# Retuned interleaving of the next projection with the delta-rule recurrence and the attention loop, across all engines

A Trainium2 kernel in raw Bass, reviewed for correctness before it was run.

## The reference

~~~python
import jax, jax.numpy as jnp
from jax import lax
import numpy as np
D_MODEL = 1024
BATCH = 1
SEQ = 1024
DEPTH = 2
N_MIXERS = 2
EPS = 1e-6
A_HEADS = 8
A_HEAD_DIM = D_MODEL // A_HEADS
A_KEY_DIM = A_HEADS * A_HEAD_DIM
A_VAL_DIM = A_HEADS * A_HEAD_DIM
A_QKV_DIM = 2 * A_KEY_DIM + A_VAL_DIM
A_IN_DIM = A_QKV_DIM + A_VAL_DIM + 2 * A_HEADS
CONV_WIDTH = 4
CHUNK = 64
B_HEADS = 8
B_HEAD_DIM = D_MODEL // B_HEADS
B_WIDTH = B_HEADS * B_HEAD_DIM
B_IN_DIM = 4 * B_WIDTH
Q_BLOCK = 128
N_A_LAYERS = (DEPTH + 1) // 2
N_B_LAYERS = DEPTH // 2
kernel_name = 'hybrid_gated_deltanet_stick_breaking'
def rmsnorm(x, w):
    xf = x.astype(jnp.float32)
    y = xf * lax.rsqrt(jnp.mean(xf * xf, axis=-1, keepdims=True) + EPS) * w.astype(jnp.float32)
    return y.astype(x.dtype)
def l2norm(x):
    xf = x.astype(jnp.float32)
    return xf * lax.rsqrt(jnp.sum(xf * xf, axis=-1, keepdims=True) + EPS)
def causal_depthwise_conv(x, w):
    K, C = w.shape
    return lax.conv_general_dilated(
        x, w[:, None, :].astype(x.dtype), window_strides=(1,), padding=[(K - 1, 0)],
        dimension_numbers=('NWC', 'WIO', 'NWC'), feature_group_count=C)
def chunk_gated_delta_rule(q, k, v, g, beta):
    Bsz, T, H, Dk = q.shape
    Dv = v.shape[-1]
    N = T // CHUNK
    def to_chunks(a):
        a = a.reshape((Bsz, N, CHUNK, H) + a.shape[3:])
        return jnp.moveaxis(a, 3, 2)
    q, k, v, g, beta = map(to_chunks, (q, k, v, g, beta))
    g = jnp.cumsum(g, axis=-1)
    idx = jnp.arange(CHUNK)
    causal = idx[:, None] >= idx[None, :]
    strict = idx[:, None] > idx[None, :]
    decay = jnp.exp(jnp.where(causal, g[..., :, None] - g[..., None, :], -jnp.inf))
    kb = k * beta[..., None]
    vb = v * beta[..., None]
    lower = jnp.where(strict, jnp.einsum('bnhik,bnhjk->bnhij', kb, k) * decay, 0.0)
    tri = lower + jnp.eye(CHUNK, dtype=jnp.float32)
    rhs = jnp.concatenate([vb, kb * jnp.exp(g)[..., None]], axis=-1)
    sol = lax.linalg.triangular_solve(tri, rhs, left_side=True, lower=True)
    u = sol[..., :Dv]
    w = sol[..., Dv:]
    attn_intra = jnp.einsum('bnhik,bnhjk->bnhij', q, k) * decay
    q_g = q * jnp.exp(g)[..., None]
    k_tail = k * jnp.exp(g[..., -1:] - g)[..., None]
    g_last = jnp.exp(g[..., -1])
    xs = tuple(jnp.moveaxis(a, 1, 0) for a in (u, w, attn_intra, q_g, k_tail, g_last))
    def step(S, inp):
        u_i, w_i, a_i, qg_i, kt_i, gl_i = inp
        v_new = u_i - jnp.einsum('bhck,bhkv->bhcv', w_i, S)
        o_i = jnp.einsum('bhck,bhkv->bhcv', qg_i, S) + jnp.einsum('bhij,bhjv->bhiv', a_i, v_new)
        S = S * gl_i[..., None, None] + jnp.einsum('bhck,bhcv->bhkv', kt_i, v_new)
        return S, o_i
    S0 = jnp.zeros((Bsz, H, Dk, Dv), jnp.float32)
    _, o = lax.scan(step, S0, xs)
    return o.transpose(1, 0, 3, 2, 4).reshape(Bsz, T, H, Dv)
def gated_deltanet_branch(h, w_in, conv_w, a_log, dt_bias, o_norm, w_out):
    Bsz, T, _ = h.shape
    proj = h @ w_in
    qkv, z, b_logit, a_logit = jnp.split(
        proj, [A_QKV_DIM, A_QKV_DIM + A_VAL_DIM, A_QKV_DIM + A_VAL_DIM + A_HEADS], axis=-1)
    qkv = jax.nn.silu(causal_depthwise_conv(qkv, conv_w))
    q, k, v = jnp.split(qkv, [A_KEY_DIM, 2 * A_KEY_DIM], axis=-1)
    q = l2norm(q.reshape(Bsz, T, A_HEADS, A_HEAD_DIM)) * (A_HEAD_DIM ** -0.5)
    k = l2norm(k.reshape(Bsz, T, A_HEADS, A_HEAD_DIM))
    v = v.reshape(Bsz, T, A_HEADS, A_HEAD_DIM).astype(jnp.float32)
    beta = jax.nn.sigmoid(b_logit.astype(jnp.float32))
    g = -jnp.exp(a_log.astype(jnp.float32)) * jax.nn.softplus(
        a_logit.astype(jnp.float32) + dt_bias.astype(jnp.float32))
    o = chunk_gated_delta_rule(q, k, v, g, beta)
    o = rmsnorm(o, o_norm) * jax.nn.silu(z.reshape(Bsz, T, A_HEADS, A_HEAD_DIM).astype(jnp.float32))
    return o.reshape(Bsz, T, A_VAL_DIM).astype(h.dtype) @ w_out
def stick_breaking_branch(h, w_in, w_out):
    Bsz, T, _ = h.shape
    proj = h @ w_in
    q, k, v, gate = jnp.split(proj, 4, axis=-1)
    def heads(t):
        return t.reshape(Bsz, T, B_HEADS, B_HEAD_DIM).transpose(0, 2, 1, 3)
    q, k, v = heads(q), heads(k), heads(v)
    nb = T // Q_BLOCK
    q_blocks = q.reshape(Bsz, B_HEADS, nb, Q_BLOCK, B_HEAD_DIM).transpose(2, 0, 1, 3, 4)
    key_pos = jnp.arange(T)
    scale = B_HEAD_DIM ** -0.5
    def block(args):
        q_blk, start = args
        qpos = start + jnp.arange(Q_BLOCK)
        mask = key_pos[None, :] < qpos[:, None]
        z = jnp.einsum('bhqd,bhsd->bhqs', q_blk, k).astype(jnp.float32) * scale
        log_1m = jnp.where(mask, jax.nn.log_sigmoid(-z), 0.0)
        tail = lax.cumsum(log_1m, axis=3, reverse=True) - log_1m
        A = jnp.where(mask, jnp.exp(jax.nn.log_sigmoid(z) + tail), 0.0)
        return jnp.einsum('bhqs,bhsd->bhqd', A.astype(v.dtype), v)
    o = lax.map(block, (q_blocks, jnp.arange(nb) * Q_BLOCK))
    o = o.transpose(1, 0, 3, 2, 4).reshape(Bsz, T, B_WIDTH)
    return (o * jax.nn.silu(gate)) @ w_out
def setup_inputs(seed: int = 0) -> dict:
    key = jax.random.key(seed)
    ks = jax.random.split(key, 14)
    f32 = jnp.float32
    x = jax.random.normal(ks[0], (BATCH, SEQ, D_MODEL), f32)
    norm_w = 1.0 + 0.02 * jax.random.normal(ks[1], (DEPTH, D_MODEL), f32)
    a_w_in = jax.random.normal(ks[2], (N_A_LAYERS, D_MODEL, A_IN_DIM), f32) * D_MODEL ** -0.5
    a_conv_w = jax.random.normal(ks[3], (N_A_LAYERS, CONV_WIDTH, A_QKV_DIM), f32) * CONV_WIDTH ** -0.5
    a_a_log = jnp.log(jax.random.uniform(ks[4], (N_A_LAYERS, A_HEADS), f32, 1.0, 16.0))
    dt = jnp.exp(jax.random.uniform(ks[5], (N_A_LAYERS, A_HEADS), f32, np.log(1e-3), np.log(1e-1)))
    a_dt_bias = dt + jnp.log(-jnp.expm1(-dt))
    a_o_norm = 1.0 + 0.02 * jax.random.normal(ks[6], (N_A_LAYERS, A_HEAD_DIM), f32)
    a_w_out = jax.random.normal(ks[7], (N_A_LAYERS, A_VAL_DIM, D_MODEL), f32) * A_VAL_DIM ** -0.5
    b_w_in = jax.random.normal(ks[8], (N_B_LAYERS, D_MODEL, B_IN_DIM), f32) * D_MODEL ** -0.5
    b_w_out = jax.random.normal(ks[9], (N_B_LAYERS, B_WIDTH, D_MODEL), f32) * B_WIDTH ** -0.5
    final_norm_w = 1.0 + 0.02 * jax.random.normal(ks[10], (D_MODEL,), f32)
    return {'x': x, 'norm_w': norm_w, 'a_w_in': a_w_in, 'a_conv_w': a_conv_w, 'a_a_log': a_a_log,
            'a_dt_bias': a_dt_bias, 'a_o_norm': a_o_norm, 'a_w_out': a_w_out,
            'b_w_in': b_w_in, 'b_w_out': b_w_out, 'final_norm_w': final_norm_w}
def reference(x, norm_w, a_w_in, a_conv_w, a_a_log, a_dt_bias, a_o_norm, a_w_out, b_w_in, b_w_out, final_norm_w):
    h = x
    for i in range(DEPTH):
        u = rmsnorm(h, norm_w[i])
        j = i // N_MIXERS
        if i % N_MIXERS == 0:
            h = h + gated_deltanet_branch(u, a_w_in[j], a_conv_w[j], a_a_log[j], a_dt_bias[j],
                                          a_o_norm[j], a_w_out[j])
        else:
            h = h + stick_breaking_branch(u, b_w_in[j], b_w_out[j])
    return rmsnorm(h, final_norm_w)
_drawn_inputs = setup_inputs
def setup_inputs(seed=0):
    import zlib
    import numpy as np
    out = dict(_drawn_inputs(seed))
    spreads = {}
    factors = {}
    for name, (base, spread) in spreads.items():
        noise = np.random.default_rng([zlib.crc32(name.encode()), seed]).standard_normal(out[name].shape)
        drawn = base * np.exp(spread * noise) if base else spread * noise
        out[name] = __import__('jax').numpy.asarray(drawn.astype(out[name].dtype))
    for name, factor in factors.items():
        out[name] = (out[name] * factor).astype(out[name].dtype)
    return out
~~~

## The kernel before

This version passed the check below.

Parts that the change does not touch are left out, as marked.

~~~python
from contextlib import ExitStack
from math import log
import concourse.bass as bass
from concourse import mybir
ALU = mybir.AluOpType
ACT = mybir.ActivationFunctionType
F32 = mybir.dt.float32
F32R = mybir.dt.float32r
P = 128
D = 1024
T = 1024
KB = D // P
NC = T // P
H = 8
HALF = 512
MMS = 3 * KB
EPS = 1e-6
LEVELS = 7
BIG = 1e30
LN_EXP = "natural_log_exp_and_others"
PREP_GAPS = (40, 10, 12, 12, 10)
INV_GAPS = (2, 2, 1) * 5 + (2, 2)
REC_GAPS = (2, 4, 3) * 7 + (2, 4, 2)
B_GAPS = (18, 20)
ATT_GAPS = (10, 2, 7, 4, 3, 2, 7, 4, 3, 2, 7, 4, 3, 2, 7, 4, 3, 2, 7, 0, 3, 2, 6, 0, 3, 2, 6, 0, 3, 2, 6, 0)
class Signal:
    def __init__(self, handle, per, credit=0):
        self.handle, self.per, self.credit = handle, per, credit
    def wait(self, eng, rnd, n):
        eng.wait_ge(self.handle, (rnd + self.credit) * self.per + n)
def build(nc, x, norm_w, a_w_in, a_conv_w, a_a_log, a_dt_bias, a_o_norm, a_w_out,
          b_w_in, b_w_out, final_norm_w, out):
    V, A, G, PE = nc.vector, nc.scalar, nc.gpsimd, nc.tensor
    resid = nc.dram_tensor("resid", (2, KB, P, T), F32).ap()
    x_v = x.rearrange("a (n p) d -> (a p) n d", p=P)
    out_v = out.rearrange("a (n p) d -> n (a p) d", p=P)
    wa_v = a_w_in[0].rearrange("(k p) n -> p k n", p=P)
    wao_v = a_w_out[0].rearrange("(k p) n -> p k n", p=P)
    wb_v = b_w_in[0].rearrange("(k p) n -> p k n", p=P)
    wbo_v = b_w_out[0].rearrange("(k p) n -> p k n", p=P)
    with ExitStack() as ctx:
        def sb(name, shape, dt=F32, stack=ctx):
            return stack.enter_context(nc.sbuf_tensor(name, shape, dt))
        def sem(name):
            return ctx.enter_context(nc.semaphore(name))
        psum = ctx.enter_context(nc.psum_tensor("psum", [P, 8, HALF], F32))
# ... lines 47 to 60 left out
        NORM_COL, ONORM_COL = 96, 120
# ... lines 62 to 75 left out
        after = sd("after", [P, P])
        level = sd("level", [P, LEVELS, P])
        graw = sd("graw", [P, H, NC])
        gates = sd("gates", [P, H, 4, NC])
# ... lines 80 to 170 left out
        tok_done = sig("tok_done", 4)
        lb_done = [sig(f"lb_done{g}", LEVELS) for g in range(2)]
        t0_done = [sig(f"t0_done{g}", 1) for g in range(2)]
        inv_mm = [sig(f"inv_mm{g}", 18) for g in range(2)]
# ... lines 175 to 206 left out
        av_ready = sig("av_ready", 12)
        bo_done = sig("bo_done", 2, 1)
        block = ctx.enter_context(nc.Block())
        engines = 5
# ... lines 211 to 214 left out
        OUT_A, IN_B, OUT_B = H, H + 2, 2 * H + 2
        LAST = 4 * (OUT_B + 2)
        GATES = (-1, 3)
        B_COLS = (0, D, 3 * D, 2 * D)
# ... lines 219 to 233 left out
        def products(q, b, first, last, u_round=None, by_k=False, frees=False):
            for m in range(first, last):
                if by_k:
                    k, half, part = m // 6, m % 6 // 3, m % 3
                else:
                    half, k, part = m // MMS, m % MMS // 3, m % 3
                if m == 0:
# ... lines 241 to 253 left out
            for b in range(4):
                lo, hi = max(first - 2 * MMS * b, 0), min(last - 2 * MMS * b, 2 * MMS)
                if lo < hi:
                    products(q, b, lo, hi)
        class Fill:
            def __init__(self, run, unit):
                self.run, self.unit, self.done = run, unit, 0
            def to(self, products_before):
                while self.run is not None and self.done + self.unit <= products_before:
                    self.run(self.done // self.unit)
                    self.done += self.unit
        QUAD = 4 * 2 * MMS
        def positions(start, gaps):
            return [start + sum(gaps[:n]) for n in range(len(gaps) + 1)]
        AT_SUMS, AT_ARGS, AT_GRAM, AT_TOK, AT_T0, *_ = positions(PREP_GAPS[0], PREP_GAPS[1:])
        AT_INV = positions(AT_T0, INV_GAPS)[1:]
        AT_REC = positions(AT_INV[-1], REC_GAPS)
        TAP_INV = {l: (l - 1,) for l in range(1, 5)}
        TAP_REC = {n: t for n, t in enumerate(((4,), (5,), (6,), (7,), (), (8,), (9,), (10, 11)))}
        AT_VT, AT_SC1 = B_GAPS[0], B_GAPS[0] + B_GAPS[1]
        ATT = positions(AT_SC1, ATT_GAPS)[1:]
        ATT_SC, ATT_TR, ATT_AV, ATT_AV1 = (ATT[n::4] for n in range(4))
        Q_BLOCKS = list(range(NC - 1, -1, -1))
        GROUPS = [(s, g) for s in range(NC) for g in range((Q_BLOCKS[s] + 4) // 4)]
        def half_of(tensor, half):
            return tensor[:, 4 * half:4 * half + 4, :]
        def bank(n, blocks=4):
            return psum[:, n, 0:blocks * P].rearrange("p (a b) -> p a b", a=blocks)
        def banks(n):
            return psum[:, n:n + 2, :].rearrange("p a b -> p (a b)")
        gate_bank = banks(2).rearrange("p (n c) -> p n c", n=NC)
        CONSTS_A = 8 + 3 * LEVELS
        GATE_RAW = 5
        @block.sync
        def _(sp):
            sp.wait_ge(consts_d, 1)
# ... lines 290 to 319 left out
            for cb in range(KB):
# ... lines 321 to 324 left out
                if n < KB:
                    load_w(sp, OUT_A, n, wao_v[:, :, n * P:(n + 1) * P])
                else:
                    load_w(sp, IN_B, n - KB, wb_v[:, :, B_COLS[n - KB]:B_COLS[n - KB] + P])
                if cb >= 1:
# ... lines 330 to 359 left out
        def _(pool):
# ... lines 361 to 386 left out
            n += 2
            for l in range(LEVELS):
                size = 1 << l
                view = level[:, l, :].rearrange("p (a b c) -> p a b c", b=2, c=size)
# ... lines 391 to 396 left out
            def decay_sums(h):
                log_decay = graw[:, h, :].unsqueeze(2).broadcast_to((P, NC, P)) if isinstance(h, int) else \
                    graw[:, bass.ds(h, 1), :].rearrange("p a n -> p (a n)").unsqueeze(2).broadcast_to((P, NC, P))
                if not isinstance(h, int) or h > 0:
# ... lines 401 to 404 left out
            def head(h, follow):
                fill = Fill(None if not follow else lambda e: e % 2 == 1 and split_next(e // 2), MMS)
                def split_next(b):
                    nb = b + 2
                    split_lo(h + (1 + nb // 4), nb % 4)
                def level_mask(l, g):
                    if l == 0:
                        gram_done.wait(pool, h, 4 if g else 2)
                    else:
                        inv_mm[g].wait(pool, h, 1 if l == 1 else 3 * (l - 1) - 1)
                        if l == 1:
                            t0_done[g].wait(pool, h, 1)
                    G.tensor_tensor(Lb[:, g], half_of(dec, g),
                                    level[:, l:l + 1, :].broadcast_to((P, 4, P)), ALU.mult
                                    ).then_inc(lb_done[g].handle, 1)
                fill.to(AT_ARGS)
                dec_ready.wait(pool, h, 2)
                G.tensor_tensor(decT[:, :, :], decT[:, :, :],
                                upto[:, :].unsqueeze(1).broadcast_to((P, NC, P)), ALU.mult
                                ).then_inc(dec_mask.handle, 1)
                cur_done.wait(pool, h, 1)
                G.tensor_tensor(dec[:, :, :], dec[:, :, :],
                                cur[:, 0, :].unsqueeze(2).broadcast_to((P, NC, P)), ALU.mult
                                ).then_inc(dec_mask.handle, 1)
                fill.to(AT_TOK)
                for g in range(2):
                    level_mask(0, g)
                for l in range(1, LEVELS):
                    fill.to(AT_T0 if l == 1 else AT_INV[3 * l - 4])
                    for g in range(2):
                        level_mask(l, g)
                for n in range(NC):
                    fill.to(AT_REC[3 * n + 1])
                    if n == 1 and follow:
                        decay_sums(h + 1)
                fill.to(QUAD)
            split_lo(0, 1)
            split_lo(0, 2)
            pool.wait_ge(gate_dve, GATE_RAW)
            decay_sums(0)
            for b in range(1, 4):
                split_lo((b + 2) // 4, (b + 2) % 4)
            with pool.Fori(0, H - 1) as h:
                head(h, True)
            head(H - 1, False)
            arrive(pool)
# ... lines 451 to 479 left out
        def _(act):
            def square(rnd, cb):
                if cb >= 3:
                    acc_done.wait(act, rnd, cb - 2)
                A.activation(acc[:, :] if cb == 0 else sq[:, cb % 2], xT[:, cb, :], ACT.Square
                             ).then_inc(sq_done.handle, 1)
            def u_upper(rnd, cb):
# ... lines 487 to 502 left out
            def transposed(cb):
                if cb % 2 == 0:
# ... lines 505 to 508 left out
                    act.wait_ge(xt_act, cb + 2)
                else:
                    act.wait_ge(xt_dve, cb + 1)
            act.wait_ge(cols_done, 1)
# ... lines 513 to 530 left out
            def silu_a(nh):
                first = isinstance(nh, int) and nh == 0
                convs.wait(act, nh, 8)
                for n, s in enumerate((1, 0)):
                    A.activation(conv[:, s], conv[:, s], ACT.Silu).then_inc(silus.handle, 1)
                if not first:
                    vn_ready.wait(act, nh - 1, 8)
                for n, s in enumerate((1, 0)):
                    silus.wait(act, nh, n + 1)
                    A.activation(sq_kq[n], conv[:, s], ACT.Square).then_inc(sq_ready.handle, 1)
# ... lines 541 to 566 left out
            def head(h, follow):
                fill = Fill(None if not follow else lambda e: split_a(h + 1, e), MMS)
                fill.to(AT_SUMS)
                for n in range(2):
                    sums_ready.wait(act, h, n + 1)
                    A.activation(rs_kq[n], banks(2 + 2 * n), ACT.Ln, bias=eps_d[:, 0:1]).then_inc(ln_done.handle, 1)
                for n in range(2):
                    ln_done.wait(act, h, n + 1)
                    A.activation(rs_kq[n], rs_kq[n], ACT.Exp, scale=-0.5,
                                 bias=(0.0, q_scale[:, 0:1])[n]).then_inc(rs_ready.handle, 1)
                fill.to(AT_ARGS)
                for n, (dst, bk) in enumerate(((flat(decT), 6), (flat(dec), 2), (eg, 4))):
                    args_ready.wait(act, h, n + 1)
                    A.activation(dst, banks(bk), ACT.Exp).then_inc(dec_ready.handle, 1)
                fill.to(AT_T0)
                for g in range(2):
                    inv_mm[g].wait(act, h, 1)
                    A.activation(half_of(invT, g), bank(2 + 2 * g), ACT.Copy).then_inc(inv_ev[g].handle, 1)
                for l in range(1, LEVELS):
                    fill.to(AT_INV[3 * l - 3])
                    for g in range(2):
                        inv_mm[g].wait(act, h, 3 * l - 1)
                        A.activation(Xs[:, g], bank(2 + 2 * g), ACT.Copy).then_inc(inv_ev[g].handle, 1)
                    if l < LEVELS - 1:
                        fill.to(AT_INV[3 * l - 2])
                        for g in range(2):
                            inv_mm[g].wait(act, h, 3 * l + 1)
                            A.activation(inv[:, g], bank(2 + 2 * g), ACT.Copy).then_inc(inv_ev[g].handle, 1)
                    if not follow:
                        output_upper(OUT_A, l - 1)
                for n in range(NC):
                    fill.to(AT_REC[3 * n + 2])
                    vn_ready.wait(act, h, n + 1)
                    A.activation(v_new[:, :], psum[:, 3, 0:P], ACT.Copy).then_inc(vn_done.handle, 1)
                    fill.to(AT_REC[3 * n + 3])
                    if n % 4 == 3:
                        o_ready.wait(act, h, n // 4 + 1)
                        A.activation(o_sq(n // 4), psum[:, 4 + n // 4], ACT.Square).then_inc(osq_done.handle, 1)
                    if n == NC - 1:
                        fill.to(QUAD)
                    if n == 0 and not follow:
                        output_upper(OUT_A, LEVELS - 1)
                    if n in (5, NC - 1):
                        half = n // 4 if n == NC - 1 else 0
                        osum_ready.wait(act, h, half + 1)
                        A.activation(o_rs(half), psum[:, 7], ACT.Ln, bias=eps_d[:, 0:1], scale=1.0 / P
                                     ).then_inc(oln_done.handle, 1)
                        oln_done.wait(act, h, half + 1)
                        A.activation(o_rs(half), o_rs(half), ACT.Exp, scale=-0.5).then_inc(ors_ready.handle, 1)
                if follow:
                    silu_a(h + 1)
            with act.Fori(0, H - 1) as h:
                head(h, True)
            head(H - 1, False)
            arrive(act)
            all_arrived(act, 2)
            output_upper(OUT_A, H - 1)
            def out_block(cb):
                act.wait_ge(proj_taken, number(OUT_A, cb) * 2 + 2)
                split_hi(OUT_A + (cb + 2) // 4 if cb + 2 < KB else IN_B, (cb + 2) % 4)
                if cb == KB - 1:
                    u_upper(1, cb)
                square(1, cb)
            for cb in range(KB - 1):
                out_block(cb)
            for k in range(KB - 1):
                act.wait_ge(u_free, k + 1)
# ... lines 634 to 638 left out
            def take_b(nh, e):
                b, half = e // 2, e % 2
                if half == 0 and not (isinstance(nh, int) and nh == 0):
                    if b < 2:
                        bqk_done.wait(act, nh - 1, b + 1)
                    elif b == 2:
                        bg_done.wait(act, nh - 1, 1)
                    else:
                        vt_ready.wait(act, nh - 1, 2)
                take(nh + IN_B, b, half, b_raw[:, b, half * HALF:(half + 1) * HALF])
# ... lines 649 to 652 left out
            def attend(h, follow):
                fill = Fill(None if not follow else lambda e: take_b(h + 1, e), MMS)
                gn_done.wait(act, h, 1)
                bo_done.wait(act, h - 1, 2)
                A.activation(b_g[:, :], b_raw[:, 2], ACT.Silu).then_inc(bg_done.handle, 1)
                A.preload_act_table_set(LN_EXP)
                def softplus(s):
                    w, slot, bk = (Q_BLOCKS[s] + 1) * P, s % 2, 2 + 2 * (s % 2)
                    mask_done.wait(act, h, s + 1)
                    A.activation(soft[:, slot, 0:w], banks(bk)[:, 0:w], ACT.Abs).then_inc(soft_a.handle, 1)
                    soft_a.wait(act, h, s + 1)
                    A.activation(soft[:, slot, 0:w], soft[:, slot, 0:w], ACT.Exp, scale=-1.0).then_inc(soft_b.handle, 1)
                    soft_b.wait(act, h, s + 1)
                    A.activation(soft[:, slot, 0:w], soft[:, slot, 0:w], ACT.Ln, bias=1.0).then_inc(soft_c.handle, 1)
                fill.to(AT_SC1)
                softplus(0)
                for s in range(NC):
                    fill.to(ATT_SC[s])
                    if s + 1 < NC:
                        softplus(s + 1)
                    w, slot = (Q_BLOCKS[s] + 1) * P, s % 2
                    arg_done.wait(act, h, s + 1)
                    A.activation(stick[:, slot, 0:w], stick[:, slot, 0:w], ACT.Exp).then_inc(a_done.handle, 1)
                    if not follow and s < H - 1:
                        output_upper(OUT_B, s)
                fill.to(QUAD)
            with act.Fori(0, H - 1) as h:
                attend(h, True)
            attend(H - 1, False)
            arrive(act)
            all_arrived(act, 4)
            output_upper(OUT_B, H - 1)
            for cb in range(KB - 2):
                act.wait_ge(proj_taken, number(OUT_B, cb) * 2 + 2)
                split_hi(OUT_B + (cb + 2) // 4, (cb + 2) % 4)
            for n in range(NC):
                act.wait_ge(fin_ready, n + 1)
                if n >= 2:
                    act.wait_ge(fin_sum, n)
                A.activation(sq[:, 0], banks(2 + 2 * (n % 2)), ACT.Square,
                             accum_out=fin_s[:, n, 0:1]).then_inc(fin_sum, 1)
                act.wait_ge(fin_sum, n + 1)
                A.activation(fin_s[:, n, 1:2], fin_s[:, n, 0:1], ACT.Ln, bias=eps_d[:, 0:1], scale=1.0 / D
# ... lines 696 to 699 left out
        def _(dve):
# ... lines 701 to 762 left out
            def conv_tap(nh, tap_no):
                first = isinstance(nh, int) and nh == 0
                s, w = tap_no // 4, tap_no % 4
                if tap_no == 0:
                    w_src = taps[:, :, :, 0] if first else \
                        taps[:, :, :, bass.ds(nh, 1)].rearrange("p w s a -> p w (s a)")
                    V.tensor_copy(curw[:, :, :], w_src).then_inc(curw_done.handle, 1)
# ... lines 770 to 773 left out
                if w == 0:
# ... lines 775 to 777 left out
                    V.tensor_scalar(conv[:, s], tap, curw[:, w, s:s + 1], None, ALU.mult
                                    ).then_inc(convs.handle, 1)
                else:
                    convs.wait(dve, nh, tap_no)
                    V.scalar_tensor_tensor(out=conv[:, s], in0=tap, scalar=curw[:, w, s:s + 1],
                                           in1=conv[:, s], op0=ALU.mult, op1=ALU.add
                                           ).then_inc(convs.handle, 1)
            def take_a(nh, e):
                b, half = e // 2, e % 2
                if half == 0:
                    if b < 2 and not (isinstance(nh, int) and nh == 0):
                        if b == 0:
                            convs.wait(dve, nh - 1, 12)
                        else:
                            silus.wait(dve, nh - 1, 4)
                    if b >= 2:
# ... lines 794 to 804 left out
            def head(h, follow):
                fill = Fill(None if not follow else lambda e: take_a(h + 1, e), MMS)
                def taps_at(stops, n):
                    for tap_no in stops.get(n, ()):
                        if follow:
                            conv_tap(h + 1, tap_no)
                        elif tap_no < H - 1:
                            output_lower(1, tap_no)
                src = gates[:, h] if isinstance(h, int) else \
                    gates[:, bass.ds(h, 1)].rearrange("p a g n -> p (a g) n")
                dve.wait_ge(gate_dve, 6)
                dve.wait_ge(gate_act, 8)
                V.tensor_copy(cur[:, :, :], src).then_inc(cur_done.handle, 1)
                fill.to(AT_ARGS)
                for n, (dst, s) in enumerate(((kT, 1), (qT, 0))):
                    rs_ready.wait(dve, h, n + 1)
                    V.tensor_tensor(flat(dst), conv[:, s], rs_kq[n], ALU.mult).then_inc(norm_done.handle, 1)
# ... lines 822 to 824 left out
                for half in range(2):
                    for n, (dst, bk) in enumerate(((dec, (6, 2)[half]), (decT, (7, 3)[half]))):
                        gram_ready.wait(dve, h, 2 * half + n + 1)
                        V.tensor_tensor(half_of(dst, half), bank(bk), half_of(dst, half), ALU.mult
# ... lines 829 to 843 left out
                for g in range(2):
                    lb_done[g].wait(dve, h, 1)
                    V.scalar_tensor_tensor(out=inv[:, g], in0=Lb[:, g], scalar=-1.0,
                                           in1=ident[:, :].unsqueeze(1).broadcast_to((P, 4, P)),
                                           op0=ALU.mult, op1=ALU.add).then_inc(t0_done[g].handle, 1)
                for l in range(1, LEVELS):
                    fill.to(AT_INV[3 * l - 3])
                    for g in range(2):
                        inv_mm[g].wait(dve, h, 3 * l)
                        V.tensor_tensor(half_of(invT, g), half_of(invT, g), bank(3 + 2 * g), ALU.subtract
                                        ).then_inc(inv_up[g].handle, 1)
                    taps_at(TAP_INV, l)
                def norm_o(half):
                    t = slice(half * HALF, (half + 1) * HALF)
                    dst = o_all[:, h, t] if isinstance(h, int) else \
                        o_all[:, bass.ds(h, 1), t].rearrange("p a t -> p (a t)")
                    o_copied.wait(dve, h, half + 1)
                    ors_ready.wait(dve, h, half + 1)
                    V.tensor_tensor(o_nrm(half), o_nrm(half), o_rs(half), ALU.mult).then_inc(on_done.handle, 1)
                    on_done.wait(dve, h, half + 1)
                    silus.wait(dve, h, 4)
                    V.tensor_tensor(dst, o_nrm(half), z_s[:, t], ALU.mult).then_inc(og_done.handle, 1)
                for n in range(NC):
                    fill.to(AT_REC[3 * n])
                    if n == 0:
                        tok_done.wait(dve, h, 3)
                        V.tensor_copy(rhs[:, :], v_beta[:, 0, :]).then_inc(rhs_done.handle, 1)
                    else:
                        ks_ready.wait(dve, h, n)
                        if n == 4:
                            tok_done.wait(dve, h, 4)
                        V.scalar_tensor_tensor(out=rhs[:, :], in0=psum[:, 2, 0:P], scalar=cur[:, 1, n:n + 1],
                                               in1=v_beta[:, n, :], op0=ALU.mult, op1=ALU.add
                                               ).then_inc(rhs_done.handle, 1)
                    taps_at(TAP_REC, n)
                    fill.to(AT_REC[3 * n + 2])
                    if n < NC - 1:
                        su_ready.wait(dve, h, n + 1)
                        if n == 0:
                            V.tensor_copy(state[:, 1], psum[:, 6, 0:P]).then_inc(state_done.handle, 1)
                        else:
                            state_done.wait(dve, h, n)
                            V.scalar_tensor_tensor(out=state[:, (n + 1) % 2], in0=state[:, n % 2],
                                                   scalar=cur[:, 3, n:n + 1], in1=psum[:, 6, 0:P],
                                                   op0=ALU.mult, op1=ALU.add).then_inc(state_done.handle, 1)
                    if n % 4 == 3:
                        half = n // 4
                        osq_done.wait(dve, h, half + 1)
                        V.tensor_scalar(o_nrm(half), psum[:, 4 + half], cols[:, ONORM_COL:ONORM_COL + 1], None,
                                        ALU.mult).then_inc(o_copied.handle, 1)
                    if n == 5:
                        norm_o(0)
                fill.to(QUAD)
                norm_o(1)
            with dve.Fori(0, H - 1) as h:
                head(h, True)
            head(H - 1, False)
            arrive(dve)
            all_arrived(dve, 2)
            output_lower(1, H - 1)
            def add_residual(q, cb):
                back = (cb // 2 + 1) + (0 if q == OUT_A else KB // 2)
                dve.wait_ge(res_back[cb % 2], 16 * back)
                for half in range(2):
                    t = slice(half * HALF, (half + 1) * HALF)
                    dve.wait_ge(proj_ready, number(q, cb) * 2 + half + 1)
                    V.tensor_tensor(xT[:, cb, t], psum[:, half], res_in[:, cb % 2, t], ALU.add
                                    ).then_inc(proj_taken, 1)
            for cb in range(KB - 1):
                add_residual(OUT_A, cb)
            for k in range(KB - 1):
# ... lines 915 to 920 left out
            def attend(h, follow):
# ... lines 922 to 936 left out
                def copy_aT(s, group):
                    for i, (gs, g) in enumerate(GROUPS):
                        if gs != s or g != group:
                            continue
# ... lines 941 to 945 left out
                    if group == 1 and s >= 0 and s % 4 == 3:
                        half = 1 - s // 4
                        t = slice(half * HALF, (half + 1) * HALF)
                        dst = o_all[:, h, t] if isinstance(h, int) else \
                            o_all[:, bass.ds(h, 1), t].rearrange("p a t -> p (a t)")
                        av_ready.wait(dve, h, (8, 12)[s // 4])
                        bg_done.wait(dve, h, 1)
                        V.tensor_tensor(dst, psum[:, 7], b_g[:, t], ALU.mult).then_inc(bo_done.handle, 1)
                dve.wait_ge(consts, CONSTS_A + 2)
                mask(0)
# ... lines 956 to 973 left out
                for g in range(2):
                    copy_aT(NC - 1, g)
            dve.sem_inc(bo_done.handle, 2)
            dve.wait_ge(rst_done, 2)
            with dve.Fori(0, H - 1) as h:
# ... lines 979 to 993 left out
        def _(pe):
# ... lines 995 to 1039 left out
            flat_g = flat(graw)
            for i, m in enumerate((upto, after, ones)):
                PE.matmul(psum[:, 4, 64 * i:64 * i + 64], m[:, :], flat_g, start=True, stop=True
                          ).then_inc(gate_pe, 1)
            project(0, 2 * MMS, QUAD)
            def head(h, follow):
                fill = Fill(None if not follow else lambda m: project(h + 1, m, m + 1), 1)
                fill.to(AT_SUMS)
                for n in range(2):
# ... lines 1049 to 1072 left out
                silus.wait(pe, h, 3)
                for s, (src, bk) in enumerate(((flat(kT), 4), (conv[:, 2], 6))):
                    if s == 1:
                        gram_done.wait(pe, h, 2)
                    for half in range(2):
# ... lines 1078 to 1081 left out
                        mm.then_inc(tok_ready.handle, 1)
                fill.to(AT_T0)
                tok_done.wait(pe, h, 2)
                for g in range(2):
# ... lines 1086 to 1088 left out
                    mm.then_inc(inv_mm[g].handle, 1)
                for l in range(1, LEVELS):
                    for g in range(2):
                        lb_done[g].wait(pe, h, l + 1)
# ... lines 1093 to 1098 left out
                        mm.then_inc(inv_mm[g].handle, 1)
                    fill.to(AT_INV[3 * l - 3])
                    for g in range(2):
                        inv_ev[g].wait(pe, h, 2 * l)
# ... lines 1103 to 1105 left out
                        mm.then_inc(inv_mm[g].handle, 1)
                    fill.to(AT_INV[3 * l - 2])
                    if l < LEVELS - 1:
                        for g in range(2):
                            inv_up[g].wait(pe, h, l)
# ... lines 1111 to 1113 left out
                            mm.then_inc(inv_mm[g].handle, 1)
                        fill.to(AT_INV[3 * l - 1])
                for g in range(2):
                    inv_up[g].wait(pe, h, LEVELS - 1)
                tok_done.wait(pe, h, 4)
                for n in range(NC):
                    if n > 0:
                        state_done.wait(pe, h, n)
                        PE.matmul(psum[:, 2, 0:P], kT[:, n, :], state[:, n % 2], start=True, stop=True
                                  ).then_inc(ks_ready.handle, 1)
                    fill.to(AT_REC[3 * n + 1])
                    rhs_done.wait(pe, h, n + 1)
                    PE.matmul(psum[:, 3, 0:P], invT[:, n, :], rhs[:, :], start=True, stop=True
                              ).then_inc(vn_ready.handle, 1)
                    half, t = n // 4, slice(n % 4 * P, (n % 4 + 1) * P)
                    if n > 0:
                        PE.matmul(psum[:, 4 + half, t], state[:, n % 2], qT[:, n, :], start=True, stop=False)
                    fill.to(AT_REC[3 * n + 2])
                    vn_done.wait(pe, h, n + 1)
                    if n < NC - 1:
                        PE.matmul(psum[:, 6, 0:P], k_tail[:, n, :], v_new[:, :], start=True, stop=True
                                  ).then_inc(su_ready.handle, 1)
                    mm = PE.matmul(psum[:, 4 + half, t], v_new[:, :], decT[:, n, :], start=n == 0, stop=True)
                    if n % 4 == 3:
                        mm.then_inc(o_ready.handle, 1)
                    fill.to(AT_REC[3 * n + 3])
                    if n == NC - 1:
                        fill.to(QUAD)
                    if not follow and n < H - 1:
                        products(OUT_A, 0, 6 * n, 6 * n + 6, 1, by_k=True)
                    if n in (5, NC - 1):
                        part_no = n // 4 if n == NC - 1 else 0
                        osq_done.wait(pe, h, part_no + 1)
                        if part_no == 1:
                            oln_done.wait(pe, h, 1)
                        PE.matmul(psum[:, 7], ones[:, :], o_sq(part_no), start=True, stop=True
                                  ).then_inc(osum_ready.handle, 1)
                o_copied.wait(pe, h, 2)
                oln_done.wait(pe, h, 2)
            with pe.Fori(0, H - 1) as h:
                head(h, True)
            head(H - 1, False)
            arrive(pe)
            products(OUT_A, 0, 6 * KB - 6, 6 * KB, 1, by_k=True)
            project(OUT_A, 2 * MMS, QUAD)
            project(OUT_A + 1, 0, QUAD - 2 * MMS)
            products(OUT_A + 1, 3, 0, 2 * MMS, by_k=True, frees=True)
            products(IN_B, 0, 0, 2 * MMS, 2, by_k=True)
            block_sum(1)
            arrive(pe)
            project(IN_B, 2 * MMS, 4 * MMS)
            rms_to_tokens(1)
            project(IN_B, 4 * MMS, QUAD)
            def attend(h, follow):
                fill = Fill(None if not follow else lambda m: project(h + (IN_B + 1), m, m + 1), 1)
                def scores(s):
                    if s >= NC:
# ... lines 1171 to 1179 left out
                def weigh(s):
                    qb = Q_BLOCKS[s]
                    t = slice(qb % 4 * P, (qb % 4 + 1) * P)
                    fill.to(ATT_TR[s])
                    a_done.wait(pe, h, s + 1)
                    if s == 4:
                        bo_done.wait(pe, h, 1)
                    for i, (gs, g) in enumerate(GROUPS):
                        if gs != s:
                            continue
                        n = min(4, qb + 1 - 4 * g)
                        if i >= 1:
                            at_done.wait(pe, h, i)
                        for j in range(n):
                            blk = 4 * g + j
                            mm = PE.transpose(psum[:, 6, j * P:(j + 1) * P],
                                              stick[:, s % 2, blk * P:(blk + 1) * P], ident[:, :])
                        mm.then_inc(at_ready.handle, 1)
                        fill.to((ATT_AV, ATT_AV1)[g][s])
                        at_done.wait(pe, h, i + 1)
                        for j in range(n):
                            blk = 4 * g + j
                            mm = PE.matmul(psum[:, 7, t], b_v[:, blk, :], aT[:, i % 2, j],
                                           start=blk == 0, stop=blk == qb)
                        mm.then_inc(av_ready.handle, 1)
                bqk_done.wait(pe, h, 2)
                scores(0)
                fill.to(AT_VT)
                pe.wait_ge(proj_taken, number(h + IN_B, 3) * 2 + 2)
                for half in range(2):
                    for i in range(4):
                        n = 4 * half + i
                        mm = PE.transpose(psum[:, 6 + half, i * P:(i + 1) * P],
                                          b_raw[:, 3, n * P:(n + 1) * P], ident[:, :])
                    mm.then_inc(vt_ready.handle, 1)
                fill.to(AT_SC1)
                scores(1)
                vt_done.wait(pe, h, 2)
                for s in range(NC):
                    fill.to(ATT_SC[s])
                    scores(s + 2)
                    weigh(s)
                    if not follow and s < H - 1:
                        products(OUT_B, 0, 6 * s, 6 * s + 6, 3, by_k=True)
                bo_done.wait(pe, h, 2)
                fill.to(QUAD)
            all_arrived(pe, 3)
            with pe.Fori(0, H - 1) as h:
                attend(h, True)
            attend(H - 1, False)
            arrive(pe)
            products(OUT_B, 0, 6 * KB - 6, 6 * KB, 3, by_k=True)
            project(OUT_B, 2 * MMS, QUAD)
            project(OUT_B + 1, 0, QUAD)
            all_arrived(pe, 4)
            pe.wait_ge(proj_taken, 2 * LAST + 2)
            for n in range(NC):
                if n >= 2:
                    pe.wait_ge(fin_done, n - 1)
                for cb in range(KB):
                    mm = PE.transpose(psum[:, 2 + 2 * (n % 2) + cb // 4, cb % 4 * P:(cb % 4 + 1) * P],
                                      xT[:, cb, n * P:(n + 1) * P], ident[:, :])
                mm.then_inc(fin_ready, 1)
_INS = ["x", "norm_w", "a_w_in", "a_conv_w", "a_a_log", "a_dt_bias", "a_o_norm", "a_w_out",
        "b_w_in", "b_w_out", "final_norm_w"]
def kernel(**inputs):
    import numpy as np
    import concourse.bacc as bacc
# ... lines 1248 to 1250 left out
    for name in _INS:
        a = np.ascontiguousarray(inputs[name])
        arrays[f"in_{name}"] = a
        args.append(nc.dram_tensor(f"in_{name}", a.shape, mybir.dt.from_np(a.dtype), kind="ExternalInput").ap())
    out = nc.dram_tensor("out", inputs["x"].shape, F32, kind="ExternalOutput").ap()
# ... lines 1256 to 1259 left out
~~~

## The change

The kernel hides the next head's projection matmuls inside the latency gaps of the current head, with each engine's share placed by a table of product positions. This version starts the preparation six products earlier and leaves more products for the end of the recurrence. It moves the convolution taps, the level masks, the PSUM evacuations and the output normalisation to earlier or idler slots. In the attention part it moves the wait for the last output half from the end of one head to the point in the next head where the PSUM bank is written again.

~~~diff
--- before.py
+++ after.py
@@ -17,11 +17,11 @@
 EPS = 1e-6
 LEVELS = 7
 BIG = 1e30
 LN_EXP = "natural_log_exp_and_others"
-PREP_GAPS = (40, 10, 12, 12, 10)
+PREP_GAPS = (34, 10, 12, 12, 10)
 INV_GAPS = (2, 2, 1) * 5 + (2, 2)
-REC_GAPS = (2, 4, 3) * 7 + (2, 4, 2)
+REC_GAPS = (2, 4, 3) * 7 + (2, 4, 7)
 B_GAPS = (18, 20)
 ATT_GAPS = (10, 2, 7, 4, 3, 2, 7, 4, 3, 2, 7, 4, 3, 2, 7, 4, 3, 2, 7, 0, 3, 2, 6, 0, 3, 2, 6, 0, 3, 2, 6, 0)
 class Signal:
     def __init__(self, handle, per, credit=0):
@@ -267,10 +267,10 @@
             return [start + sum(gaps[:n]) for n in range(len(gaps) + 1)]
         AT_SUMS, AT_ARGS, AT_GRAM, AT_TOK, AT_T0, *_ = positions(PREP_GAPS[0], PREP_GAPS[1:])
         AT_INV = positions(AT_T0, INV_GAPS)[1:]
         AT_REC = positions(AT_INV[-1], REC_GAPS)
-        TAP_INV = {l: (l - 1,) for l in range(1, 5)}
-        TAP_REC = {n: t for n, t in enumerate(((4,), (5,), (6,), (7,), (), (8,), (9,), (10, 11)))}
+        TAP_INV = {l: (l - 1,) for l in range(1, LEVELS)}
+        TAP_REC = {0: (6,), 1: (7,), 4: (8,), 5: (9,), 7: (10,), 8: (11,)}
         AT_VT, AT_SC1 = B_GAPS[0], B_GAPS[0] + B_GAPS[1]
         ATT = positions(AT_SC1, ATT_GAPS)[1:]
         ATT_SC, ATT_TR, ATT_AV, ATT_AV1 = (ATT[n::4] for n in range(4))
         Q_BLOCKS = list(range(NC - 1, -1, -1))
@@ -429,9 +429,9 @@
                 fill.to(AT_TOK)
                 for g in range(2):
                     level_mask(0, g)
                 for l in range(1, LEVELS):
-                    fill.to(AT_T0 if l == 1 else AT_INV[3 * l - 4])
+                    fill.to(AT_T0 if l < 3 else AT_INV[3 * l - 7])
                     for g in range(2):
                         level_mask(l, g)
                 for n in range(NC):
                     fill.to(AT_REC[3 * n + 1])
@@ -582,29 +582,26 @@
                 for g in range(2):
                     inv_mm[g].wait(act, h, 1)
                     A.activation(half_of(invT, g), bank(2 + 2 * g), ACT.Copy).then_inc(inv_ev[g].handle, 1)
                 for l in range(1, LEVELS):
-                    fill.to(AT_INV[3 * l - 3])
+                    fill.to(AT_T0 if l == 1 else AT_INV[3 * l - 4])
                     for g in range(2):
                         inv_mm[g].wait(act, h, 3 * l - 1)
                         A.activation(Xs[:, g], bank(2 + 2 * g), ACT.Copy).then_inc(inv_ev[g].handle, 1)
                     if l < LEVELS - 1:
-                        fill.to(AT_INV[3 * l - 2])
+                        fill.to(AT_INV[3 * l - 3])
                         for g in range(2):
                             inv_mm[g].wait(act, h, 3 * l + 1)
                             A.activation(inv[:, g], bank(2 + 2 * g), ACT.Copy).then_inc(inv_ev[g].handle, 1)
                     if not follow:
                         output_upper(OUT_A, l - 1)
                 for n in range(NC):
-                    fill.to(AT_REC[3 * n + 2])
+                    fill.to(AT_REC[3 * n + 1])
                     vn_ready.wait(act, h, n + 1)
                     A.activation(v_new[:, :], psum[:, 3, 0:P], ACT.Copy).then_inc(vn_done.handle, 1)
-                    fill.to(AT_REC[3 * n + 3])
                     if n % 4 == 3:
                         o_ready.wait(act, h, n // 4 + 1)
                         A.activation(o_sq(n // 4), psum[:, 4 + n // 4], ACT.Square).then_inc(osq_done.handle, 1)
-                    if n == NC - 1:
-                        fill.to(QUAD)
                     if n == 0 and not follow:
                         output_upper(OUT_A, LEVELS - 1)
                     if n in (5, NC - 1):
                         half = n // 4 if n == NC - 1 else 0
@@ -612,8 +609,9 @@
                         A.activation(o_rs(half), psum[:, 7], ACT.Ln, bias=eps_d[:, 0:1], scale=1.0 / P
                                      ).then_inc(oln_done.handle, 1)
                         oln_done.wait(act, h, half + 1)
                         A.activation(o_rs(half), o_rs(half), ACT.Exp, scale=-0.5).then_inc(ors_ready.handle, 1)
+                fill.to(QUAD)
                 if follow:
                     silu_a(h + 1)
             with act.Fori(0, H - 1) as h:
                 head(h, True)
@@ -666,16 +664,16 @@
                     A.activation(soft[:, slot, 0:w], soft[:, slot, 0:w], ACT.Ln, bias=1.0).then_inc(soft_c.handle, 1)
                 fill.to(AT_SC1)
                 softplus(0)
                 for s in range(NC):
-                    fill.to(ATT_SC[s])
                     if s + 1 < NC:
                         softplus(s + 1)
                     w, slot = (Q_BLOCKS[s] + 1) * P, s % 2
                     arg_done.wait(act, h, s + 1)
                     A.activation(stick[:, slot, 0:w], stick[:, slot, 0:w], ACT.Exp).then_inc(a_done.handle, 1)
                     if not follow and s < H - 1:
                         output_upper(OUT_B, s)
+                    fill.to(ATT_TR[s])
                 fill.to(QUAD)
             with act.Fori(0, H - 1) as h:
                 attend(h, True)
             attend(H - 1, False)
@@ -875,8 +873,10 @@
                         V.scalar_tensor_tensor(out=rhs[:, :], in0=psum[:, 2, 0:P], scalar=cur[:, 1, n:n + 1],
                                                in1=v_beta[:, n, :], op0=ALU.mult, op1=ALU.add
                                                ).then_inc(rhs_done.handle, 1)
                     taps_at(TAP_REC, n)
+                    if n == 6:
+                        norm_o(0)
                     fill.to(AT_REC[3 * n + 2])
                     if n < NC - 1:
                         su_ready.wait(dve, h, n + 1)
                         if n == 0:
@@ -890,12 +890,12 @@
                         half = n // 4
                         osq_done.wait(dve, h, half + 1)
                         V.tensor_scalar(o_nrm(half), psum[:, 4 + half], cols[:, ONORM_COL:ONORM_COL + 1], None,
                                         ALU.mult).then_inc(o_copied.handle, 1)
-                    if n == 5:
-                        norm_o(0)
+                taps_at(TAP_REC, NC)
+                fill.to(AT_REC[-1])
+                norm_o(1)
                 fill.to(QUAD)
-                norm_o(1)
             with dve.Fori(0, H - 1) as h:
                 head(h, True)
             head(H - 1, False)
             arrive(dve)
@@ -1136,10 +1136,8 @@
                     mm = PE.matmul(psum[:, 4 + half, t], v_new[:, :], decT[:, n, :], start=n == 0, stop=True)
                     if n % 4 == 3:
                         mm.then_inc(o_ready.handle, 1)
                     fill.to(AT_REC[3 * n + 3])
-                    if n == NC - 1:
-                        fill.to(QUAD)
                     if not follow and n < H - 1:
                         products(OUT_A, 0, 6 * n, 6 * n + 6, 1, by_k=True)
                     if n in (5, NC - 1):
                         part_no = n // 4 if n == NC - 1 else 0
@@ -1147,8 +1145,9 @@
                         if part_no == 1:
                             oln_done.wait(pe, h, 1)
                         PE.matmul(psum[:, 7], ones[:, :], o_sq(part_no), start=True, stop=True
                                   ).then_inc(osum_ready.handle, 1)
+                fill.to(QUAD)
                 o_copied.wait(pe, h, 2)
                 oln_done.wait(pe, h, 2)
             with pe.Fori(0, H - 1) as h:
                 head(h, True)
@@ -1205,8 +1204,9 @@
                 bqk_done.wait(pe, h, 2)
                 scores(0)
                 fill.to(AT_VT)
                 pe.wait_ge(proj_taken, number(h + IN_B, 3) * 2 + 2)
+                bo_done.wait(pe, h - 1, 2)
                 for half in range(2):
                     for i in range(4):
                         n = 4 * half + i
                         mm = PE.transpose(psum[:, 6 + half, i * P:(i + 1) * P],
@@ -1220,14 +1220,14 @@
                     scores(s + 2)
                     weigh(s)
                     if not follow and s < H - 1:
                         products(OUT_B, 0, 6 * s, 6 * s + 6, 3, by_k=True)
-                bo_done.wait(pe, h, 2)
                 fill.to(QUAD)
             all_arrived(pe, 3)
             with pe.Fori(0, H - 1) as h:
                 attend(h, True)
             attend(H - 1, False)
+            bo_done.wait(pe, H - 1, 2)
             arrive(pe)
             products(OUT_B, 0, 6 * KB - 6, 6 * KB, 3, by_k=True)
             project(OUT_B, 2 * MMS, QUAD)
             project(OUT_B + 1, 0, QUAD)
~~~

## The check

The check is the build for the chip, then a run in the instruction-level simulator with its race detector on. The run must end, and the outputs must be finite and agree with the reference within bounds. The ways it can end:

A. it passes
B. a data race: two accesses to the same memory (SBUF, PSUM or DRAM) that nothing orders, a PSUM bank conflict among them
C. a semaphore race: a wait that different increments can meet, or an increment or clear that is not ordered with a wait and can change what the wait sees
D. deadlock or hang: instructions wait on each other for ever, whether the build finds the cycle, the simulator stops, or the run times out
E. NaN or inf turns up in an output or on the way
F. wrong values: finite, but they differ from the reference by more than the check allows
G. a read of memory that was never written or still holds another tile's data, or an access out of bounds
H. the build refuses the kernel: no space, an operand or instruction that the hardware rules do not allow, or a check of the builder such as low-precision accumulation
I. the chip stops the program with an error

## The review, before the run

Semaphore totals are unchanged, so the main risk is order: no engine may reach a wait that only a later instruction of its own stream can satisfy.

**Positions.** `PREP_GAPS` gives AT_SUMS, AT_ARGS, AT_GRAM, AT_TOK and AT_T0 as 34, 44, 56, 68 and 78. `INV_GAPS` sums to 29, so `AT_INV[-1]` is 107. Then `AT_REC[3n]` = 107 + 9n and `AT_REC[3n+2]` = 113 + 9n, and `AT_REC[24]` is 183. A VectorE piece e runs only when `self.done + self.unit <= products_before`, which means the position is at least 24(e+1).

**Convolution taps (VectorE).** Tap 4s starts channel group s and reads the whole 1024-column raw block b = s. That block is written by `take_a` pieces 2s and 2s+1 on the same engine. The old schedule confirms the mapping: tap 0 ran with pieces 0–2 taken, tap 4 with 0–3, and tap 8 with 0–5.
- Tap 0 at l = 1: position 80, pieces 0–2 taken. Safe.
- Tap 4 at l = 5: position `AT_INV[12]` = 100, piece 3 (96) taken. Safe.
- Piece 4 (120) runs at n = 1, position 122, after taps 0–3 freed its raw slot. Safe.
- Tap 8 at n = 4: the last fill before `taps_at(TAP_REC, n)` is `fill.to(AT_REC[3 * n])`, position `AT_REC[12]` = 107 + 36 = 143. Piece 5 needs 144, so it has not run. It comes only at the following `fill.to(AT_REC[3 * n + 2])`, position 149.

The old table had 149 at n = 4 and put tap 8 at n = 5 (158), so it had slack. Now the tap is one product short and stands ahead of its own input in the VectorE stream.

The lines with the `w == 0` wait are not shown. Same-engine dependencies are semaphored throughout, for example `convs.wait(dve, nh, tap_no)`. The Trainium skill's VectorE page says the pipeline drain does not make a same-engine read-after-write safe. The tap must therefore wait for both halves of block 2, and its own engine posts the second half later. VectorE is a strict FIFO, so it would stop for ever in the first trip, h = 0.

TensorE would finish the n = 4 products and then stop at `state_done.wait(pe, h, n)` for n = 5. ScalarE would stop at `vn_ready` 6. If the hidden lines had no such wait, the tap would read a half block not yet written for this head: a race or wrong values.

**Other places checked.**
- GPSIMD masks: level l now fills to the point where TensorE issues X(l-1), and `level_mask` still waits `inv_mm` 3(l-1)-1 before overwriting `Lb`. Safe.
- ScalarE evacuations fill no further than TensorE has gone when it issues the awaited matmul. Weight block 3 (product 144) needs ScalarE's piece 3, reached at position 98. Safe.
- Piece 6 (168) runs at n = 7, position 170, after taps 4–7. TensorE's product 168 needs only piece 5. Safe if tap 8 were.
- `norm_o(0)` at n = 6 needs `ors_ready` from n = 5, which needs nothing later from VectorE. `norm_o(1)` before `fill.to(QUAD)` needs the sum that TensorE issues after position 183, which does not depend on piece 7. Safe.
- `bo_done`: with credit 1, the wait for h-1 is 2h+2, covered at h = 0 by `dve.sem_inc(bo_done.handle, 2)`. The final wait is 18 = 2 + 16. The new wait stands before bank 7 is rewritten by the transposes.
- Attention fills: `ATT_TR` advances by at most 16 per step, below the 24-product lag between a take and the bank's reuse. Safe.
- Shapes, dtypes and arithmetic are unchanged.

The place that deserves the least trust is `TAP_REC = {0: (6,), 1: (7,), 4: (8,), ...}` against `AT_REC[12]` = 143.

A 6%, B 4%, C 1%, D 85%, E 1%, F 2%, G 1%, H 0%, I 0%
Forecast: D

## The result

The version deadlocked.

~~~text
DeadlockException: Deadlock detected!
simulate(): machine quiescent with 19 timeline(s) still parked — deadlock:
  core 0 I-1855: parked on SemWait { wait: SyncWait { sync_type: semaphore, id: 117, ant_name: Some("proj_taken"), wait_mode: sem_ge_reg, wait_value: None, wait_reg: Some("DVE_tmp_1852") }, receive_overhead_ns: 7 }
  core 0 I-1857: parked on DeviceAcquire { device: Engine { engine: DVE, component: WAIT_STAGE }, role: OTHER, parts: DeviceParts { mask: 65535, mode: 0 } }
  core 0 I-1859: parked on DeviceAcquire { device: Engine { engine: DVE, component: WAIT_STAGE }, role: OTHER, parts: DeviceParts { mask: 65535, mode: 0 } }
  core 0 I-3473: parked on DeviceAcquire { device: Engine { engine: PE, component: WAIT_STAGE }, role: OTHER, parts: DeviceParts { mask: 65535, mode: 0 } }
  core 0 I-3473: parked on SemWait { wait: SyncWait { sync_type: semaphore, id: 183, ant_name: Some("state_done"), wait_mode: sem_ge_reg, wait_value: None, wait_reg: Some("PE_tmp_3224") }, receive_overhead_ns: 29 }
  core 0 I-3474: parked on DeviceAcquire { device: Engine { engine: PE, component: WAIT_STAGE }, role: OTHER, parts: DeviceParts { mask: 65535, mode: 0 } }
  core 0 I-3475: parked on DeviceAcquire { device: Engine { engine: PE, component: WAIT_STAGE }, role: OTHER, parts: DeviceParts { mask: 65535, mode: 0 } }
  core 0 I-3477: parked on DeviceAcquire { device: Engine { engine: PE, component: WAIT_STAGE }, role: OTHER, parts: DeviceParts { mask: 65535, mode: 0 } }
  core 0 I-469: parked on SemWait { wait: SyncWait { sync_type: semaphore, id: 114, ant_name: Some("hi_done"), wait_mode: sem_ge_reg, wait_value: None, wait_reg: Some("Pool_tmp_466") }, receive_overhead_ns: 35 }
  core 0 I-470: parked on DeviceAcquire { device: Engine { engine: Pool, component: WAIT_STAGE }, role: OTHER, parts: DeviceParts { mask: 65535, mode: 0 } }
  core 0 I-5603: parked on SemWait { wait: SyncWait { sync_type: semaphore, id: 115, ant_name: Some("lo_done"), wait_mode: sem_ge_reg, wait_value: None, wait_reg: Some("SP_tmp_116") }, receive_overhead_ns: 0 }
  core 0 I-906: parked on SemWait { wait: SyncWait { sync_type: semaphore, id: 180, ant_name: Some("vn_ready"), wait_mode: sem_ge_reg, wait_value: None, wait_reg: Some("Activation_tmp_903") }, receive_overhead_ns: 8 }
  core 0 I-908: parked on DeviceAcquire { device: Engine { engine: Activation, component: WAIT_STAGE }, role: OTHER, parts: DeviceParts { mask: 65535, mode: 0 } }
  core 0 I-910: parked on DeviceAcquire { device: Engine { engine: Activation, component: WAIT_STAGE }, role: OTHER, parts: DeviceParts { mask: 65535, mode: 0 } }
[cut]
~~~

## The repair

A later version passed the same check. Against the failing version:

~~~diff
--- before.py
+++ after.py
@@ -12,21 +12,21 @@
 KB = D // P
 NC = T // P
 H = 8
 HALF = 512
 MMS = 3 * KB
 EPS = 1e-6
 LEVELS = 7
 BIG = 1e30
 LN_EXP = "natural_log_exp_and_others"
-PREP_GAPS = (34, 10, 12, 12, 10)
+PREP_GAPS = (36, 10, 12, 12, 10)
 INV_GAPS = (2, 2, 1) * 5 + (2, 2)
-REC_GAPS = (2, 4, 3) * 7 + (2, 4, 7)
+REC_GAPS = (2, 4, 3) * 7 + (2, 4, 6)
 B_GAPS = (18, 20)
 ATT_GAPS = (10, 2, 7, 4, 3, 2, 7, 4, 3, 2, 7, 4, 3, 2, 7, 4, 3, 2, 7, 0, 3, 2, 6, 0, 3, 2, 6, 0, 3, 2, 6, 0)
 class Signal:
     def __init__(self, handle, per, credit=0):
         self.handle, self.per, self.credit = handle, per, credit
     def wait(self, eng, rnd, n):
         eng.wait_ge(self.handle, (rnd + self.credit) * self.per + n)
 def build(nc, x, norm_w, a_w_in, a_conv_w, a_a_log, a_dt_bias, a_o_norm, a_w_out,
           b_w_in, b_w_out, final_norm_w, out):
~~~

## Why

**The fault.** On VectorE, convolution tap 8 is placed before the piece of evacuation that produces its input. Two changed lines meet there: `PREP_GAPS = (34, 10, 12, 12, 10)` and the entry `4: (8,)` in `TAP_REC`.

**Arithmetic.** AT_T0 is 34 + 10 + 12 + 12 + 10 = 78. `INV_GAPS` adds 29, so the recurrence starts at 107, `AT_REC[3 * n]` is 107 + 9n and `AT_REC[3 * n + 2]` is 113 + 9n. A VectorE piece covers `MMS` = 24 products, and `self.done + self.unit <= products_before` lets piece 5 run only from position 144.

**Order inside VectorE at n = 4.**
1. `fill.to(AT_REC[3 * n])` asks for 143, so piece 5 does not run.
2. The `rhs` update issues and increments `rhs_done`.
3. `taps_at(TAP_REC, n)` issues tap 8, the first tap of channel group 2, which reads raw block 2, made of pieces 4 and 5.
4. `fill.to(AT_REC[3 * n + 2])` asks for 149 and would run piece 5.

The waiter is step 3 and the holder is step 4, later in the same in-order stream. The tool shows VectorE parked on `proj_taken`. TensorE is not what is missing: before the `rhs_done` wait of n = 4 it has filled to `AT_REC[13]` = 145, so all 144 products of pieces 0–5 are issued.

**The other engines.** The `state_done` increment of n = 4 stands after step 4, so only four have been made. TensorE finishes n = 4 and stops at `state_done.wait(pe, h, n)` for n = 5. ScalarE then has no sixth `vn_ready`. GPSIMD is parked on `hi_done` and the sync engine on `lo_done`. By their names these are the weight-split chain behind ScalarE, but the lines that post them are left out.

The positions do not depend on `h`, so the first trip of the head loop must already stop. The tool does not print the trip.

**The combination matters.** With the old start of 40, position `AT_REC[12]` was 149. With tap 8 left at n = 5, the new start of 34 would give 152. Either change alone leaves this tap behind piece 5 (not run).

**The repair.** `PREP_GAPS = (36, 10, 12, 12, 10)` moves every position by two, so `AT_REC[12]` becomes 145. Piece 5 now runs at the first fill of n = 4, ahead of tap 8. This cures the order and does not hide it, though the margin is only one product. Among the VectorE positions in the printed lines, the shift also moves piece 3 from 100 to 97 and piece 6 from 170 to 169. Neither feeds a tap that it newly precedes.

`REC_GAPS = (2, 4, 3) * 7 + (2, 4, 6)` has nothing to do with the hang. It changes the last gap after the recurrence, so the final position is 184 instead of 183 (185 without it). None of these crosses a multiple of 24.

**Not settled.** The `w == 0` wait lines and the `proj_taken` target value are left out. That the parked wait belongs to tap 8 rests on the positions and on the two-product repair. The first repair line alone was not run.

## On a chip

It would hang on a chip too, because VectorE would wait on a semaphore whose remaining increment comes from a later instruction of its own queue. The Trainium skill's TensorE page calls VectorE's queue strict FIFO, and the code puts the wait first, so nothing could raise the count.

## The review in hindsight

The review was right in both letter and cause. The deciding step was to compare each tap's group with the pieces already taken, using real positions: `AT_REC[12]` = 143 against the 144 that piece 5 needs.

It then asked which later fill would supply the piece, and found it behind the tap on the same engine. It also predicted where the others would stop, `state_done` for n = 5 on TensorE and `vn_ready` 6 on ScalarE, and the tool names those two semaphores.

The wait itself was in lines left out. The review inferred it from the visible habit of same-engine semaphores and kept a race or wrong values as the alternative. The tool's `proj_taken` shows VectorE parked on such a wait, though its lines are still not printed. The repaired version passed with the rest of the change in place, which agrees with the places the review called safe.

## What to carry to other kernels

When work is interleaved by a table of positions and done in whole pieces, recompute at each consumer which pieces have been released, rounding down to the piece size. One product short means the whole piece is missing. Do this whenever a start offset and a consumer's slot change together, since each can be harmless alone. If the missing piece is issued later on the same in-order engine, the wait can never be met.
